# A change to a kernel

A Trainium2 kernel in Tile. Each change is traced through the code before it is run; then its result is given, and at the end why.

## The inputs

From the reference program:

~~~python
D_MODEL = 1024
BATCH = 1
SEQ = 512
DEPTH = 2
D_MIX = D_MODEL
CHUNK = 128
A_GROUPS = 4
A_WIDTH = D_MIX // 4
A_HEAD = A_WIDTH // A_GROUPS
B_GROUPS = 4
B_WIDTH = D_MIX // 4
CONV_W = 3
C_HEADS = 4
C_WIDTH = D_MIX // 2
C_HEAD = C_WIDTH // C_HEADS
ROPE_BASE = 10000.0
D_PROJ = 2 * A_WIDTH + 3 * B_WIDTH + 4 * C_WIDTH
D_FF = 2816
MACARON = 0.5
EPS = 1e-6
kernel_name = "hybrid_gmlp_shortconv_retention_macaron"
_drawn_inputs = setup_inputs
def setup_inputs(seed: int = 0) -> dict:
    key = jax.random.key(seed)
    ks = jax.random.split(key, 18)
    f32 = jnp.float32
    def w(k, shape, fan_in):
        return jax.random.normal(k, shape, f32) * (fan_in ** -0.5)
    def gain(k, shape):
        return 1.0 + 0.1 * jax.random.normal(k, shape, f32)
    return {
        "x": jax.random.normal(ks[0], (BATCH, SEQ, D_MODEL), f32),
        "ffn1_norm": gain(ks[1], (DEPTH, D_MODEL)),
        "ffn1_w_gate": w(ks[2], (DEPTH, D_MODEL, D_FF), D_MODEL),
        "ffn1_w_up": w(ks[3], (DEPTH, D_MODEL, D_FF), D_MODEL),
        "ffn1_w_down": w(ks[4], (DEPTH, D_FF, D_MODEL), D_FF),
        "mix_norm": gain(ks[5], (DEPTH, D_MODEL)),
        "w_in": w(ks[6], (DEPTH, D_MODEL, D_PROJ), D_MODEL),
        "gmlp_v_norm": gain(ks[7], (DEPTH, A_WIDTH)),
        "gmlp_w_s": w(ks[8], (DEPTH, A_GROUPS, CHUNK, CHUNK), CHUNK),
        "gmlp_b_s": 1.0 + 0.1 * jax.random.normal(ks[9], (DEPTH, A_GROUPS, CHUNK), f32),
        "conv_w": w(ks[10], (DEPTH, CONV_W, B_WIDTH), CONV_W),
        "ret_gn": gain(ks[11], (DEPTH, C_WIDTH)),
        "w_out": w(ks[12], (DEPTH, D_MIX, D_MODEL), D_MIX),
        "ffn2_norm": gain(ks[13], (DEPTH, D_MODEL)),
        "ffn2_w_gate": w(ks[14], (DEPTH, D_MODEL, D_FF), D_MODEL),
        "ffn2_w_up": w(ks[15], (DEPTH, D_MODEL, D_FF), D_MODEL),
        "ffn2_w_down": w(ks[16], (DEPTH, D_FF, D_MODEL), D_FF),
        "final_norm": gain(ks[17], (D_MODEL,)),
    }
def setup_inputs(seed=0):
    import zlib
    import numpy as np
    out = dict(_drawn_inputs(seed))
    spreads = {}
    factors = {}
    for name, (base, spread) in spreads.items():
        noise = np.random.default_rng([zlib.crc32(name.encode()), seed]).standard_normal(out[name].shape)
        drawn = base * np.exp(spread * noise) if base else spread * noise
        out[name] = __import__('jax').numpy.asarray(drawn.astype(out[name].dtype))
    for name, factor in factors.items():
        out[name] = (out[name] * factor).astype(out[name].dtype)
    return out
~~~

## The kernel

This version passes the check below.

~~~python
import math
from contextlib import ExitStack
import concourse.bass as bass
import concourse.tile as tile
from concourse import bass_utils, mybir
from concourse.masks import make_identity
from concourse._compat import with_exitstack
F32 = mybir.dt.float32
F32R = mybir.dt.float32r
AF = mybir.ActivationFunctionType
ALU = mybir.AluOpType
AX = mybir.AxisListType
P = 128
D = 1024
T = 512
DEPTH = 2
FF = 2816
KT = D // P
FT = FF // P
NCH = T // P
HEADS = 4
AG = 4
AH = 64
EPS = 1e-6
KP = KT // 2
FP = FT // 2
H = T // 2
CHUNKS = ((0, 2), (2, 4), (4, 6), (6, 8), (8, 11))
A11, A12, A22, S1, S2, S3, Z4 = range(7)
G1, GM, G2 = 0, 8, 16
GV, GN, CW = 24, 26, 30
PER = 36
NPAR = DEPTH * PER
C_COS, C_SIN, C_DEC, C_XI, C_ZETA = 0, 512, 1024, 1536, 2048
NCON = 2052
@with_exitstack
def trunk(ctx, tc, xt, w_gu1, w_dn1, w_in, w_out, w_gu2, w_dn2, w_last, par, con, wst, bst, gain, out):
    nc = tc.nc
    cpool = ctx.enter_context(tc.tile_pool(name="cpool", bufs=1))
    xpool = ctx.enter_context(tc.tile_pool(name="xpool", bufs=1))
    wpool = ctx.enter_context(tc.tile_pool(name="wpool", bufs=1))
    spool = ctx.enter_context(tc.tile_pool(name="spool", bufs=2))
    pp = ctx.enter_context(tc.tile_pool(name="pp", bufs=8, space=bass.MemoryType.PSUM))
    stage = {}
    def bank(name):
        return pp.tile([P, T], F32, tag="ps", name=name)
    def big(name, dt=F32):
        return stage["pool"].tile([P, 2 * T], dt, tag="h", name=name, bufs=11)
    uid = [0]
    def uniq(s):
        uid[0] += 1
        return f"{s}{uid[0]}"
    xp = [xpool.tile([P, 2 * T], F32, tag=f"x{m}", name=f"x{m}") for m in range(KP)]
    x = [xp[k // 2][:, (k % 2) * T : (k % 2 + 1) * T] for k in range(KT)]
    pcol = cpool.tile([P, NPAR], F32, name="pcol")
    nc.scalar.dma_start(pcol, par)
    pneg = cpool.tile([P, NPAR], F32, name="pneg")
    nc.vector.tensor_scalar(pneg, pcol, -1.0, None, ALU.mult)
    ones = cpool.tile([P, P], F32, name="ones")
    nc.vector.memset(ones, 1.0)
    mhalf = cpool.tile([P, 16], F32, name="mhalf")
    nc.vector.memset(mhalf, -0.5)
    table = cpool.tile([P, 1], F32, name="table")
    nc.scalar.copy(table, mhalf[:, 0:1])
    ident = cpool.tile([P, P], F32, name="ident")
    make_identity(nc, ident)
    def parts(hi, lo, src):
        nc.scalar.copy(hi, src)
        nc.vector.tensor_tensor(lo, src, hi.bitcast(F32), ALU.subtract)
    def load(src):
        n = src.shape[-1] * (src.shape[1] if len(src.shape) == 3 else 1)
        raw = wpool.tile([P, 1024], F32, tag="pt", name=uniq("raw"), bufs=3)
        w = wpool.tile([P, 2048], F32R, tag="w2", name=uniq("w"), bufs=3)
        to = raw[:, :n] if len(src.shape) == 2 else raw[:, :n].rearrange("p (d c) -> p d c", d=src.shape[1])
        nc.sync.dma_start(to, src)
        parts(w[:, :n], w[:, 1024 : 1024 + n], raw[:, :n])
        return w[:, :1024], w[:, 1024:]
    C = KP * P
    def fetch(src):
        raw = wpool.tile([P, 5 * C], F32, tag="rawq", name=uniq("rawq"), bufs=2)
        s3 = src.rearrange("p (n c) -> p n c", n=4)
        two = raw[:, : 4 * C].rearrange("p (n s c) -> p n s c", n=2, s=2)
        nc.sync.dma_start(two[:, :, 1, :], s3[:, 3:4, :].broadcast_to([P, 2, C]))
        nc.gpsimd.dma_start(
            two[:, :, 1, :], src.rearrange("p (n s c) -> p n s c", n=2, s=2)[:, :, 0, :], accum_op=ALU.add
        )
        nc.sync.dma_start(two[:, :, 0, :], s3[:, :2, :])
        state["fetched"] = nc.sync.dma_start(raw[:, 4 * C :], s3[:, 2, :])
        return raw
    def forms(raw):
        s = [raw[:, i * C : (i + 1) * C] for i in range(5)]
        d = wpool.tile([P, 6 * C], F32R, tag="w3", name=uniq("wd"), bufs=2)
        hi, lo = d[:, : 3 * C], d[:, 3 * C :]
        two = lambda t: t.rearrange("p (n c) -> p n c", n=2)
        parts(two(hi[:, : 2 * C]), two(lo[:, : 2 * C]), two(raw[:, : 4 * C])[:, :, :C])
        parts(hi[:, 2 * C :], lo[:, 2 * C :], s[4])
        nc.vector.tensor_tensor(s[4], s[1], s[4], ALU.add)
        a = wpool.tile([P, 2048], F32R, tag="w2", name=uniq("wa"), bufs=3)
        parts(a[:, : 2 * C], a[:, 2 * C :], raw[:, 3 * C :])
        nc.vector.tensor_tensor(s[2], s[4], s[2], ALU.add)
        b = wpool.tile([P, 2048], F32R, tag="w2", name=uniq("wb"), bufs=3)
        parts(b[:, : 2 * C], b[:, 2 * C :], raw[:, C : 3 * C])
        part = lambda t, n, i: (t[:, i * C : (i + 1) * C], t[:, (n + i) * C : (n + i + 1) * C])
        return {1: part(d, 3, 0), 2: part(d, 3, 1), 3: part(d, 3, 2), 7: part(a, 2, 0), 6: part(a, 2, 1),
                5: part(b, 2, 0), 4: part(b, 2, 1)}
    def load_plain(src):
        raw = wpool.tile([P, 5 * C], F32, tag="rawq", name=uniq("rawp"), bufs=2)
        nc.sync.dma_start(raw[:, : 4 * C], src)
        d = wpool.tile([P, 6 * C], F32R, tag="w3", name=uniq("wd"), bufs=2)
        e = wpool.tile([P, 2048], F32R, tag="w2", name=uniq("we"), bufs=3)
        parts(d[:, : 3 * C], d[:, 3 * C :], raw[:, : 3 * C])
        parts(e[:, :C], e[:, C : 2 * C], raw[:, 3 * C : 4 * C])
        part = lambda t, n, i: (t[:, i * C : (i + 1) * C], t[:, (n + i) * C : (n + i + 1) * C])
        return part(d, 3, 0), part(d, 3, 1), part(d, 3, 2), part(e, 1, 0)
    def mm3(ps, ah, al, bh, bl, first, last, **kw):
        nc.tensor.matmul(ps, lhsT=ah, rhs=bh, start=first, stop=False, **kw)
        nc.tensor.matmul(ps, lhsT=ah, rhs=bl, start=False, stop=False, **kw)
        nc.tensor.matmul(ps, lhsT=al, rhs=bh, start=False, stop=last, **kw)
    split = parts
    state = {}
    warm_ps = bank("warm")
    xf = [None] * KP
    def form(m, i):
        return xf[m][:, i * H : (i + 1) * H], xf[m][:, (7 + i) * H : (8 + i) * H]
    def xh(k):
        return xf[k // 2][:, (k % 2) * T : (k % 2 + 1) * T]
    def xl(k):
        return xf[k // 2][:, 2 * T + (k % 2) * T : 2 * T + (k % 2 + 1) * T]
    def scratch(i, name):
        if stage["tags"] is None:
            return big(uniq(name))
        if i == 2:
            return stage["pool"].tile([P, 4 * T], F32, tag="hp", name=uniq(name), bufs=4)
        return stage["pool"].tile([P, 2 * T], F32, tag=stage["tags"][i], name=uniq(name), bufs=2)
    def gained(m, k, gcol, hi, lo, c):
        g = pcol[:, gcol + 2 * m + k : gcol + 2 * m + k + 1]
        src = x[2 * m + k][:, c]
        nc.scalar.activation(hi, src, AF.Copy, scale=g)
        nc.vector.scalar_tensor_tensor(lo, src, g, hi.bitcast(F32), ALU.mult, ALU.subtract)
    def norm_pair(m, gcol, sums):
        f = xpool.tile([P, 14 * H], F32R, tag=f"xf{m}", name=uniq("xf"))
        xf[m] = f
        if not sums:
            for k in range(2):
                gained(m, k, gcol, xh(2 * m + k), xl(2 * m + k), slice(0, T))
            return
        gained(m, 0, gcol, f[:, :H], f[:, 7 * H : 8 * H], slice(0, H))
        gained(m, 1, gcol, f[:, H : 3 * H], f[:, 8 * H : 10 * H], slice(0, T))
    def norm_sums(m, gcol):
        f, k = xf[m], 2 * m
        w = scratch(1, "xw")
        v = scratch(0, "xv")[:, :T]
        g = gcol + k
        nc.scalar.activation(v, x[k + 1], AF.Copy, scale=pcol[:, g + 1 : g + 2])
        a12, a22 = v[:, :H], v[:, H:]
        s1, s2, s3, z4 = [w[:, i * H : (i + 1) * H] for i in range(4)]
        nc.vector.scalar_tensor_tensor(s1, x[k][:, H:], pcol[:, g : g + 1], a22, ALU.mult, ALU.subtract)
        nc.vector.scalar_tensor_tensor(s2, x[k][:, :H], pneg[:, g : g + 1], s1, ALU.mult, ALU.add)
        nc.vector.scalar_tensor_tensor(s3, s2, -1.0, a22, ALU.mult, ALU.subtract)
        nc.vector.tensor_tensor(z4, s2, a12, ALU.add)
        parts(f[:, 3 * H : 7 * H], f[:, 10 * H :], w)
    def squares(m):
        sq = scratch(1, "sq")
        nc.scalar.activation(sq, xp[m], AF.Square)
        if m == 0:
            state["acc"] = spool.tile([P, T], F32, tag="acc", name=uniq("acc"), bufs=1)
            nc.vector.tensor_tensor(state["acc"], sq[:, :T], sq[:, T:], ALU.add)
        else:
            for i in range(2):
                nc.vector.tensor_tensor(state["acc"], state["acc"], sq[:, i * T : (i + 1) * T], ALU.add)
    def norm_columns():
        acc = state["acc"]
        ps = bank(uniq("pss"))
        for n in range(NCH):
            nc.tensor.matmul(ps[:, n : n + 1], lhsT=acc[:, n * P : (n + 1) * P], rhs=ones[:, 0:1], start=True, stop=True)
        ms = spool.tile([P, NCH], F32, tag="ms", name=uniq("ms"))
        nc.vector.tensor_scalar(ms, ps[:, :NCH], 1.0 / D, EPS, ALU.mult, ALU.add)
        rc = spool.tile([P, NCH], F32, tag="rc", name=uniq("rc"))
        nc.gpsimd.tensor_tensor(rc, ms, mhalf[:, :NCH], ALU.pow)
        state["rc"] = rc
    def norm_rows():
        rc = state["rc"]
        pr = bank(uniq("psr"))
        dg = scratch(2, "dg")
        for n in range(NCH):
            d = dg[:, n * P : (n + 1) * P]
            nc.vector.tensor_scalar(d, ident, rc[:, n : n + 1], None, ALU.mult)
            nc.tensor.matmul(pr[:, n * P : (n + 1) * P], lhsT=ones, rhs=d, start=True, stop=True)
        rr = spool.tile([P, T], F32, tag="rr", name=uniq("rr"), bufs=1)
        nc.scalar.copy(rr, pr)
        state["rr"] = rr
    MOVING = {1: A11, 2: A12, 3: Z4, 4: A22, 5: S1, 6: S2, 7: S3}
    WHEN = {1: 0, 2: 1, 6: 3, 5: 4, 7: 6, 3: 9, 4: 12}
    def product(ps, n, w, first, pairs=range(KP)):
        hi, lo = w[n]
        for m in pairs:
            bh, bl = form(m, MOVING[n])
            c = slice(m * P, (m + 1) * P)
            one = first and m == pairs[0]
            nc.tensor.matmul(ps, lhsT=hi[:, c], rhs=bh, start=one, stop=False, skip_group_check=True)
            nc.tensor.matmul(ps, lhsT=hi[:, c], rhs=bl, start=False, stop=False, skip_group_check=True)
            nc.tensor.matmul(ps, lhsT=lo[:, c], rhs=bh, start=False, stop=m == pairs[-1], skip_group_check=True)
    def down_raw(l, w_dn, d, f0, n):
        raw = wpool.tile([P, 1024], F32, tag="pt", name=uniq("rawd"), bufs=3)
        nc.sync.dma_start(raw[:, : n * P], w_dn[l, d, :, f0 * P : (f0 + n) * P])
        return raw
    def down_parts(raw, n):
        w = wpool.tile([P, 12 * P], F32R, tag="wdn", name=uniq("wdn"), bufs=2)
        parts(w[:, : n * P], w[:, 6 * P : (6 + n) * P], raw[:, : n * P])
        return w
    def down_products(p, w, hs, first, last):
        n = len(hs)
        for f in range(n):
            hi, lo = w[:, f * P : (f + 1) * P], w[:, (6 + f) * P : (7 + f) * P]
            mm3(p, hi, lo, hs[f][0], hs[f][1], first and f == 0, last and f == n - 1)
    def block_down(p, l, w_dn, d, f0, hs, first, last):
        down_products(p, down_parts(down_raw(l, w_dn, d, f0, len(hs)), len(hs)), hs, first, last)
    def add_down(d, p):
        nc.vector.scalar_tensor_tensor(x[d], p, 0.5, x[d], ALU.mult, ALU.add)
    def gate_up(w_gu, first, others, tail, from_start=False):
        quads = [(p, j) for p in range(FP) for j in range(2)]
        steps = [(7 * q + t, 0, q, n) for q in range(len(quads)) for n, t in WHEN.items()]
        steps += [(t, 1, None, work) for t, work in others]
        steps.sort(key=lambda e: e[:2])
        live, gates, raws = {}, {}, {}
        def ahead(q):
            if q < len(quads) and q not in raws:
                raws[q] = fetch(w_gu[quads[q][0], quads[q][1]])
        def begin(q):
            p, j = quads[q]
            ahead(q)
            c = stage["pool"].tile([P, 2 * T], F32, tag="gu"[j], name=uniq("gu"[j]), bufs=2)
            live[q] = {"w": forms(raws[q]), "c": c}
            ahead(q + 1)
        def quarter(q, i):
            return live[q]["c"][:, i * H : (i + 1) * H]
        def psum(q, name):
            if name not in live[q]:
                live[q][name] = bank(uniq(name))[:, :H]
            return live[q][name]
        def matmuls(q, n, pairs=range(KP)):
            name = {1: "pa", 2: "pb", 3: "pc", 4: "pa", 5: "pc", 6: "pa", 7: "pa"}[n]
            fresh_bank = name not in live[q]
            product(psum(q, name), n, live[q]["w"], fresh_bank, pairs)
        def after(q, n):
            c11, c21, c12, c22 = [quarter(q, i) for i in range(4)]
            b = live[q]
            if n == 1:
                state["copied"] = nc.scalar.copy(c11, b["pa"])
            elif n == 2:
                nc.vector.tensor_tensor(c11, b["pb"], c11, ALU.add)
            elif n == 6:
                state["copied"] = nc.scalar.copy(c12, b["pa"])
            elif n == 5:
                state["copied"] = nc.scalar.copy(c22, b["pc"])
            elif n == 7:
                nc.vector.tensor_tensor(c22, c22, b["pa"], ALU.subtract)
            elif n == 3:
                nc.vector.tensor_tensor(c12, b["pc"], c12, ALU.subtract)
            else:
                nc.scalar.copy(c21, b["pa"])
                done(q)
        def done(q):
            p, j = quads[q]
            c = live.pop(q)["c"]
            if j == 0:
                c3 = c.rearrange("p (f t) -> p f t", f=2)
                rr = state["rr"].unsqueeze(1).broadcast_to([P, 2, T])
                nc.vector.tensor_tensor(c3, c3, rr, ALU.mult)
                nc.scalar.activation(c, c, AF.Silu)
                nc.vector.tensor_tensor(c3, c3, rr, ALU.mult)
                gates[p] = c
            else:
                nc.vector.tensor_tensor(c, c, gates.pop(p), ALU.mult)
                h = stage["pool"].tile([P, 4 * T], F32R, tag="hp", name=uniq("h"), bufs=4)
                parts(h[:, : 2 * T], h[:, 2 * T :], c)
                for i in range(2):
                    first.append((h[:, i * T : (i + 1) * T], h[:, (2 + i) * T : (3 + i) * T]))
        if from_start:
            norms = start(w_gu, live, done)
            skip = lambda q, n: q < 2
        else:
            begin(0)
            begin(1)
            for m in range(KP):
                for q in (0, 1):
                    for n in (1, 2):
                        ps = psum(q, ("pa", "pb")[n - 1])
                        hi, lo = live[q]["w"][n]
                        bh, bl = form(m, MOVING[n])
                        c = slice(m * P, (m + 1) * P)
                        mm3(ps, hi[:, c], lo[:, c], bh, bl, m == 0, m == KP - 1, skip_group_check=True)
            for q in (0, 1):
                for n in (1, 2):
                    after(q, n)
            wait = lambda: None
            norms = [wait, wait, norm_columns, wait, wait, norm_rows]
            skip = lambda q, n: q < 2 and n < 3
        for _, kind, q, n in steps:
            if kind:
                n()
                continue
            if skip(q, n):
                continue
            if q not in live:
                begin(q)
            matmuls(q, n)
            if norms:
                norms.pop(0)()
            after(q, n)
        tail()
    def start(w_gu, live, done):
        for k in range(12):
            warm = warm_ps[:, (k % 4) * P : (k % 4 + 1) * P]
            nc.tensor.matmul(warm, lhsT=ones, rhs=ones, start=True, stop=True)
        pool = stage["pool"]
        extra = pool.tile([P, 4 * T], F32R, tag="hp", name="a21", bufs=4)
        a21 = [(extra[:, m * H : (m + 1) * H], extra[:, (4 + m) * H : (5 + m) * H]) for m in range(KP)]
        weights = {}
        for m in range(KP):
            nc.sync.dma_start(xp[m], xt[:, 2 * m : 2 * m + 2, :])
            norm_pair(m, G1, True)
            gained(m, 0, G1, a21[m][0], a21[m][1], slice(H, T))
            if m == 0:
                weights[0] = load_plain(w_gu[0, 0])
        weights[1] = load_plain(w_gu[0, 1])
        for m in range(KP):
            norm_sums(m, G1)
        for j in range(2):
            b11, b21, b22, b12 = weights[j]
            ps = [bank(uniq("pg")) for _ in range(2)]
            for m in range(KP):
                c = slice(m * P, (m + 1) * P)
                kw = {"skip_group_check": True}
                for i, w in ((0, b21), (1, b22)):
                    hi, lo = xf[m][:, H : 3 * H], xf[m][:, 8 * H : 10 * H]
                    mm3(ps[i], w[0][:, c], w[1][:, c], hi, lo, m == 0, False, **kw)
                for i, w in ((0, b11), (1, b12)):
                    for t, a in ((slice(0, H), form(m, A11)), (slice(H, T), a21[m])):
                        mm3(ps[i][:, t], w[0][:, c], w[1][:, c], a[0], a[1], False, m == KP - 1, **kw)
            c = pool.tile([P, 2 * T], F32, tag="gu"[j], name=uniq("gu"[j]), bufs=2)
            for i in range(2):
                nc.scalar.copy(c[:, i * T : (i + 1) * T], ps[i])
            live[j] = {"c": c}
        for m in range(KP):
            squares(m)
        def rows():
            norm_rows()
            done(0)
            done(1)
        wait = lambda: None
        return [wait] * 5 + [norm_columns] + [wait] * 2 + [rows]
    def schedule(l, w_dn, hs):
        def run(d, p0, p1):
            p = bank(uniq("pdn"))
            block_down(p, l, w_dn, d, 2 * p0, hs[2 * p0 : 2 * p1], True, True)
            add_down(d, p)
        held = {}
        def fetch_first(d):
            with tc.issue_after(state["fetched"].ins):
                held[d] = down_raw(l, w_dn, d, 0, 2 * CHUNKS[0][1])
        def split_first(d):
            with tc.issue_after(state["copied"].ins):
                held[d] = down_parts(held[d], 2 * CHUNKS[0][1])
        def run_first(d):
            p = bank(uniq("pdn"))
            down_products(p, held.pop(d), hs[: 2 * CHUNKS[0][1]], True, True)
            add_down(d, p)
        jobs = []
        for p0, p1 in CHUNKS[:-1]:
            for d in range(KT):
                t = 14 * p1 + 10 + 3.5 * d
                if p0:
                    jobs.append((t, lambda d=d, p0=p0, p1=p1: run(d, p0, p1)))
                else:
                    jobs.append((t - 10, lambda d=d: fetch_first(d)))
                    jobs.append((t - 4, lambda d=d: split_first(d)))
                    jobs.append((t, lambda d=d: run_first(d)))
        return jobs
    def ffn(l, w_gu, w_dn, after):
        with tc.tile_pool(name=uniq("ffn"), bufs=1, reuse_waits="tile") as pool:
            stage["pool"], stage["tags"] = pool, "gu"
            hs, opened = [], {}
            p0, p1 = CHUNKS[-1]
            f0, f1, f2 = 2 * p0, 2 * p1 - 2, 2 * p1
            def open_block(d):
                opened[d] = bank(uniq("pdn"))
                block_down(opened[d], l, w_dn, d, f0, hs[f0:f1], True, False)
            others = schedule(l, w_dn, hs)
            others += [(14 * p1 + t, lambda d=d: open_block(d)) for d, t in enumerate((0, 3, 6, 7))]
            def tail():
                hi, lo = load(w_dn[l, :4, :, f1 * P : f2 * P].rearrange("d p c -> p d c"))
                for d in range(KT):
                    if d in opened:
                        for i in range(2):
                            c = slice((2 * d + i) * P, (2 * d + i + 1) * P)
                            h = hs[f1 + i]
                            mm3(opened[d], hi[:, c], lo[:, c], h[0], h[1], False, i == 1)
                    else:
                        opened[d] = bank(uniq("pdn"))
                        block_down(opened[d], l, w_dn, d, f0, hs[f0:f2], True, True)
                    add_down(d, opened[d])
                    after(d)
            gate_up(w_gu[l], hs, others, tail, l == 0 and w_gu is w_gu1)
    def last_ffn(l, w_gu, w_dn):
        pool = ctx.enter_context(tc.tile_pool(name="last", bufs=1, reuse_waits="tile"))
        stage["pool"], stage["tags"] = pool, "gu"
        xtok, hs, ps = {}, [], {}
        p0, p1 = CHUNKS[-1]
        f0, nf = 2 * p0, 2 * (p1 - p0)
        deps = spool.tile([P, 1], F32, tag="deps", name=uniq("deps"))
        nc.vector.memset(deps, D * EPS)
        def turn(s):
            pt = [bank(uniq("pxt")) for _ in range(NCH)]
            for n in range(NCH):
                for j in range(4):
                    nc.tensor.transpose(pt[n][:, j * P : (j + 1) * P], x[4 * s + j][:, n * P : (n + 1) * P], ident)
            tok = [xpool.tile([P, 2 * T], F32, tag=f"x{2 * s + j}", name=uniq("xtok")) for j in range(2)]
            for n in range(NCH):
                xtok[n, s] = tok[n // 2][:, (n % 2) * T : (n % 2 + 1) * T]
                nc.scalar.copy(xtok[n, s], pt[n])
        def part(w, f, n, s):
            hi, lo = w
            t, c = slice(n * P, (n + 1) * P), slice(s * T, (s + 1) * T)
            if (n, s) not in ps:
                ps[n, s] = bank(uniq("pdn"))
            h = hs[f0 + f]
            mm3(ps[n, s], h[0][:, t], h[1][:, t], hi[:, c], lo[:, c], f == 0, f == nf - 1)
        def whole(f):
            w = load(w_last[f0 + f])
            for n in range(NCH):
                for s in range(2):
                    part(w, f, n, s)
        def tail():
            for s in range(2):
                turn(s)
            for f in range(nf - 3):
                whole(f)
            ws = [load(w_last[f0 + f]) for f in range(nf - 3, nf)]
            gt = pool.tile([P, 2 * T], F32, tag="g", name="gn", bufs=2)
            gn = [gt[:, s * T : (s + 1) * T] for s in range(2)]
            nc.sync.dma_start(gt, gain.broadcast_to([P, D]))
            nc.vector.tensor_scalar(gt, gt, D**0.5, None, ALU.mult)
            for n in range(NCH):
                ss = spool.tile([P, 2], F32, tag="ss", name=uniq("ss"))
                ot = pool.tile([P, 2 * T], F32, tag="u", name=uniq("o"), bufs=2)
                sq = pool.tile([P, 2 * T], F32, tag="g", name=uniq("sq"), bufs=2)
                o = [ot[:, s * T : (s + 1) * T] for s in range(2)]
                for s in range(2):
                    for f in range(nf - 3, nf):
                        part(ws[f - nf + 3], f, n, s)
                    y = xtok[n, s]
                    nc.vector.scalar_tensor_tensor(y, ps[n, s], 0.5, y, ALU.mult, ALU.add)
                    nc.scalar.activation(sq[:, s * T : (s + 1) * T], y, AF.Square, accum_out=ss[:, s : s + 1])
                    nc.vector.tensor_tensor(o[s], y, gn[s], ALU.mult)
                r = spool.tile([P, 1], F32, tag="r", name=uniq("r"))
                nc.vector.scalar_tensor_tensor(r, ss[:, 0:1], ss[:, 1:2], deps, ALU.add, ALU.add)
                rf = spool.tile([P, 1], F32, tag="rf", name=uniq("rf"))
                nc.gpsimd.tensor_tensor(rf, r, mhalf[:, 0:1], ALU.pow)
                nc.scalar.activation(o[0], o[0], AF.Copy, scale=rf)
                nc.vector.tensor_scalar(o[1], o[1], rf, None, ALU.mult)
                for s in range(2):
                    nc.sync.dma_start(out[n * P : (n + 1) * P, s * T : (s + 1) * T], o[s])
        gate_up(w_gu[l], hs, schedule(l, w_dn, hs), tail)
    def mixer(l, after):
        with tc.tile_pool(name=uniq("mix"), bufs=1, reuse_waits="tile") as pool:
            stage["pool"], stage["tags"] = pool, None
            mixing(l, after)
    def mixing(l, after):
        base = l * PER
        ct = wpool.tile([P, 6 * C], F32, tag="w3", name=uniq("ct"), bufs=2)
        nc.sync.dma_start(ct[:, :NCON], con)
        side = wpool.tile([P, 6 * C], F32, tag="w3", name=uniq("side"), bufs=2)
        rt, av = side[:, : 2 * T], side[:, 2 * T : 4 * T]
        wsm = wpool.tile([P, 12 * P], F32, tag="wdn", name=uniq("ws"), bufs=2)
        ws = wsm[:, : AG * P].rearrange("p (g t) -> p g t", g=AG)
        nc.sync.dma_start(ws, wst[l])
        bs = [wsm[:, AG * P + j * P : AG * P + (j + 1) * P] for j in range(2)]
        for g in range(AG):
            nc.sync.dma_start(
                bs[g // 2][(g % 2) * AH : (g % 2 + 1) * AH, :], bst[l, g : g + 1, :].broadcast_to([AH, P])
            )
        for g in range(AG):
            nc.gpsimd.affine_select(
                out=ws[:, g, :], in_=ws[:, g, :], compare_op=ALU.is_ge, fill=0.0, base=0,
                pattern=[[1, P]], channel_multiplier=-1,
            )
        def temp(name):
            return stage["pool"].tile([P, T], F32, tag="y", name=uniq(name), bufs=2)
        def project(block, name):
            hi, lo = load(w_in[l, block])
            p = bank(uniq(name))
            for k in range(KT):
                c = slice(k * P, (k + 1) * P)
                mm3(p, hi[:, c], lo[:, c], xh(k), xl(k), k == 0, k == KT - 1)
            return p
        def project_tokens(block, name):
            ps = [bank(uniq(name)) for _ in range(NCH)]
            for j in range(4):
                hi, lo = load(w_in[l, block + j])
                for n in range(NCH):
                    t = slice(n * P, (n + 1) * P)
                    for k in (2 * j, 2 * j + 1):
                        c = slice((k % 2) * T, (k % 2 + 1) * T)
                        mm3(ps[n], xh(k)[:, t], xl(k)[:, t], hi[:, c], lo[:, c], k == 0, k == KT - 1)
            return ps
        qk = [big(uniq("q")) for _ in range(2)] + [big(uniq("k")) for _ in range(2)]
        head = lambda w, h: qk[2 * w + h // 2][:, (h % 2) * T : (h % 2 + 1) * T]
        ahead = [project(0, "pqk")]
        norm_columns()
        ahead.append(project(1, "pqk"))
        norm_rows()
        rc, rr = state["rc"], state["rr"]
        for w in range(2):
            for h in range(HEADS):
                p = ahead.pop(0) if ahead else project(4 * w + h, "pqk")
                if w == 0 and h == 0:
                    nc.vector.tensor_tensor(rt[:, :T], ct[:, C_COS : C_COS + T], rr, ALU.mult)
                    nc.vector.tensor_tensor(rt[:, T : 2 * T], ct[:, C_SIN : C_SIN + T], rr, ALU.mult)
                o = head(w, h)
                s = temp("rs")
                nc.vector.tensor_tensor(o, p, rt[:, :T], ALU.mult)
                nc.vector.tensor_tensor(s[:64, :], p[64:, :], rt[64:, T : 2 * T], ALU.mult)
                nc.vector.tensor_tensor(s[64:, :], p[:64, :], rt[:64, T : 2 * T], ALU.mult)
                nc.vector.tensor_tensor(o, o, s, ALU.add)
        vt = [big(uniq("vt")) for _ in range(2)]
        tok = lambda tiles, n: tiles[n // 2][:, (n % 2) * T : (n % 2 + 1) * T]
        for n, p in enumerate(project_tokens(8, "pv")):
            nc.scalar.activation(tok(vt, n), p, AF.Copy, scale=rc[:, n : n + 1])
        sc = [big(uniq("sc")) for _ in range(2)]
        for n in range(NCH):
            p = bank(uniq("psc"))
            t = slice(n * P, (n + 1) * P)
            for h in range(HEADS):
                nc.tensor.matmul(p[:, h * P : (h + 1) * P], lhsT=head(1, h)[:, t], rhs=head(0, h)[:, t], start=True, stop=True)
            nc.vector.tensor_tensor(tok(sc, n), p, ct[:, C_DEC : C_DEC + T], ALU.mult)
        qx = qk[:2]
        for h in range(HEADS):
            nc.vector.tensor_tensor(
                qx[h // 2][:, (h % 2) * T + P : (h % 2 + 1) * T].rearrange("p (n t) -> p n t", n=NCH - 1),
                head(0, h)[:, P:].rearrange("p (n t) -> p n t", n=NCH - 1),
                ct[:, C_XI + h * P : C_XI + (h + 1) * P].unsqueeze(1).broadcast_to([P, NCH - 1, P]),
                ALU.mult,
            )
        kz = [big(uniq("kz")) for _ in range(2)]
        for n in range(NCH - 1):
            p = bank(uniq("pkt"))
            for h in range(HEADS):
                nc.tensor.transpose(p[:, h * P : (h + 1) * P], head(1, h)[:, n * P : (n + 1) * P], ident)
            nc.vector.tensor_tensor(
                tok(kz, n).rearrange("p (h d) -> p h d", h=HEADS),
                p.rearrange("p (h d) -> p h d", h=HEADS),
                ct[:, C_ZETA : C_ZETA + HEADS].unsqueeze(2).broadcast_to([P, HEADS, P]),
                ALU.mult,
            )
        ys = [None] * KT
        hi, lo = load(w_in[l, 16])
        hi2, lo2 = load(w_in[l, 17])
        for n in range(NCH):
            p = bank(uniq("pav"))
            t = slice(n * P, (n + 1) * P)
            for k in range(KT):
                wh, wl = (hi, lo) if k < 4 else (hi2, lo2)
                c = slice((k % 4) * 256, (k % 4 + 1) * 256)
                mm3(p[:, :256], xh(k)[:, t], xl(k)[:, t], wh[:, c], wl[:, c], k == 0, k == KT - 1)
            nc.scalar.activation(av[:, n * 256 : (n + 1) * 256], p[:, :256], AF.Gelu_apprx_tanh, scale=rc[:, n : n + 1])
        st = [big(uniq("st")) for _ in range(2)]
        for n in range(NCH - 1):
            p = bank(uniq("pkv"))
            for h in range(HEADS):
                c = slice(h * P, (h + 1) * P)
                nc.tensor.matmul(p[:, c], lhsT=tok(kz, n)[:, c], rhs=tok(vt, n)[:, c], start=True, stop=True)
            if n == 0:
                nc.scalar.copy(tok(st, 0), p)
            else:
                for h in range(HEADS):
                    c = slice(h * P, (h + 1) * P)
                    gamma = math.exp(P * math.log1p(-(2.0 ** (-5 - h))))
                    nc.vector.scalar_tensor_tensor(tok(st, n)[:, c], tok(st, n - 1)[:, c], gamma, p[:, c], ALU.mult, ALU.add)
        layernorm(av, av, NCH * AG, AH)
        sg = [big(uniq("sg")) for _ in range(2)]
        for n, p in enumerate(project_tokens(12, "pg")):
            nc.scalar.activation(tok(sg, n), p, AF.Silu, scale=rc[:, n : n + 1])
        for n in range(NCH):
            p = bank(uniq("pret"))
            t = slice(n * P, (n + 1) * P)
            for h in range(HEADS):
                c = slice(h * P, (h + 1) * P)
                nc.tensor.matmul(p[:, c], lhsT=tok(sc, n)[:, c], rhs=tok(vt, n)[:, c], start=True, stop=n == 0)
                if n:
                    nc.tensor.matmul(
                        p[:, c], lhsT=qx[h // 2][:, (h % 2) * T + n * P : (h % 2) * T + (n + 1) * P],
                        rhs=tok(st, n - 1)[:, c], start=False, stop=True,
                    )
            yn = temp("yn")
            layernorm(yn, p, HEADS, P)
            nc.vector.tensor_tensor(tok(sg, n), yn, tok(sg, n), ALU.mult)
        def conv(j):
            z = big(uniq("z"))
            p = project(18 + j, "pcg")
            nc.vector.tensor_tensor(z[:, :T], p, rr, ALU.mult)
            p = project(20 + j, "pxin")
            nc.vector.tensor_tensor(z[:, :T], p, z[:, :T], ALU.mult)
            nc.vector.tensor_tensor(z[:, :T], z[:, :T], rr, ALU.mult)
            w = lambda i: pcol[:, base + CW + 2 * i + j : base + CW + 2 * i + j + 1]
            o = z[:, T:]
            nc.vector.tensor_scalar(o, z[:, :T], w(2), None, ALU.mult)
            nc.vector.scalar_tensor_tensor(o[:, 1:], z[:, : T - 1], w(1), o[:, 1:], ALU.mult, ALU.add)
            nc.vector.scalar_tensor_tensor(o[:, 2:], z[:, : T - 2], w(0), o[:, 2:], ALU.mult, ALU.add)
            nc.vector.tensor_tensor(o, o, rr, ALU.mult)
            p = project(22 + j, "pbg")
            nc.vector.tensor_tensor(o, p, o, ALU.mult)
            y = big(uniq("yb"), F32R)
            split(y[:, :T], y[:, T:], o)
            ys[2 + j] = y
        conv(0)
        psv = [bank(uniq("psv")) for _ in range(2)]
        for g in range(AG):
            for n in range(NCH):
                nc.tensor.matmul(
                    psv[g // 2][(g % 2) * AH : (g % 2 + 1) * AH, n * P : (n + 1) * P],
                    lhsT=av[:, n * 256 + g * AH : n * 256 + (g + 1) * AH], rhs=ws[:, g, :], start=True, stop=True,
                )
        sv = big(uniq("sv"))
        for j in range(2):
            nc.vector.scalar_tensor_tensor(
                sv[:, j * T : (j + 1) * T].rearrange("p (n t) -> p n t", n=NCH),
                psv[j].rearrange("p (n t) -> p n t", n=NCH),
                pcol[:, base + GV + j : base + GV + j + 1],
                bs[j].unsqueeze(1).broadcast_to([P, NCH, P]),
                ALU.mult, ALU.add,
            )
        conv(1)
        for h in range(HEADS):
            p = bank(uniq("pyt"))
            for n in range(NCH):
                nc.tensor.transpose(p[:, n * P : (n + 1) * P], tok(sg, n)[:, h * P : (h + 1) * P], ident)
            y = big(uniq("yc"), F32R)
            g = pcol[:, base + GN + h : base + GN + h + 1]
            nc.scalar.activation(y[:, :T], p, AF.Copy, scale=g)
            nc.vector.scalar_tensor_tensor(y[:, T:], p, g, y.bitcast(F32)[:, :T], ALU.mult, ALU.subtract)
            ys[4 + h] = y
        for j in range(2):
            p = project(24 + j, "pu")
            u = temp("u")
            nc.vector.tensor_tensor(u, p, rr, ALU.mult)
            nc.scalar.activation(u, u, AF.Gelu_apprx_tanh)
            b = temp("ya")
            nc.vector.tensor_tensor(b, u, sv[:, j * T : (j + 1) * T], ALU.mult)
            y = big(uniq("yu"), F32R)
            split(y[:, :T], y[:, T:], b)
            ys[j] = y
        order = [4, 5, 6, 7, 2, 3, 0, 1]
        for d in range(KT):
            hi, lo = load(w_out[l, d])
            p = bank(uniq("pout"))
            for i, k in enumerate(order):
                c = slice(k * P, (k + 1) * P)
                mm3(p, hi[:, c], lo[:, c], ys[k][:, :T], ys[k][:, T:], i == 0, i == KT - 1)
            nc.vector.tensor_tensor(x[d], x[d], p, ALU.add)
            after(d)
    def layernorm(dst, src, groups, width):
        s3 = src.rearrange("p (g d) -> p g d", g=groups)
        d3 = dst.rearrange("p (g d) -> p g d", g=groups)
        n = groups * width
        mean = spool.tile([P, groups], F32, tag="mean", name=uniq("mean"))
        nc.vector.tensor_reduce(mean, s3, AX.X, ALU.add)
        nc.vector.tensor_scalar(mean, mean, 1.0 / width, None, ALU.mult)
        nc.vector.tensor_tensor(d3, s3, mean.unsqueeze(2).broadcast_to([P, groups, width]), ALU.subtract)
        sq = big(uniq("lsq"))
        nc.scalar.activation(sq[:, :n], dst, AF.Square)
        var = spool.tile([P, groups], F32, tag="var", name=uniq("var"))
        nc.vector.tensor_reduce(var, sq[:, :n].rearrange("p (g d) -> p g d", g=groups), AX.X, ALU.add)
        nc.vector.tensor_scalar(var, var, 1.0 / width, EPS, ALU.mult, ALU.add)
        rs = spool.tile([P, groups], F32, tag="rs", name=uniq("rs"))
        nc.gpsimd.tensor_tensor(rs, var, mhalf[:, :groups], ALU.pow)
        nc.vector.tensor_tensor(d3, d3, rs.unsqueeze(2).broadcast_to([P, groups, width]), ALU.mult)
    def part_and_squares(col, sums):
        def f(d):
            if d % 2:
                norm_pair(d // 2, col, sums)
                if sums:
                    norm_sums(d // 2, col)
                squares(d // 2)
        return f
    for l in range(DEPTH):
        base = l * PER
        ffn(l, w_gu1, w_dn1, part_and_squares(base + GM, False))
        mixer(l, part_and_squares(base + G2, True))
        if l + 1 < DEPTH:
            ffn(l, w_gu2, w_dn2, part_and_squares(base + PER + G1, True))
        else:
            last_ffn(l, w_gu2, w_dn2)
def _constants(np):
    half = P // 2
    inv = (np.float32(10000.0) ** (-np.arange(half, dtype=np.float32) / np.float32(half))).astype(np.float32)
    ang = np.arange(T, dtype=np.float32)[None, :] * inv[:, None]
    cos, sin = np.cos(ang).astype(np.float32), np.sin(ang).astype(np.float32)
    con = np.zeros((P, NCON), np.float32)
    con[:, C_COS : C_COS + T] = np.concatenate([cos, cos])
    con[:, C_SIN : C_SIN + T] = np.concatenate([sin, -sin])
    log_g = np.log1p(-np.exp2(-5.0 - np.arange(HEADS, dtype=np.float64)))
    i = np.arange(P, dtype=np.float64)
    diff = i[None, :] - i[:, None]
    scale = P**-0.5
    for h in range(HEADS):
        dec = np.where(diff >= 0, np.exp(log_g[h] * np.maximum(diff, 0.0)), 0.0) * scale
        con[:, C_DEC + h * P : C_DEC + (h + 1) * P] = dec
        con[:, C_XI + h * P : C_XI + (h + 1) * P] = np.exp(log_g[h] * (i + 1.0))[None, :]
        con[:, C_ZETA + h] = np.exp(log_g[h] * (P - 1 - i)) * scale
    return con
def _layout(np, inp):
    f = lambda n: np.asarray(inp[n])
    arrays = {"xt": f("x").reshape(T, KT, P).transpose(2, 1, 0)}
    for i in (1, 2):
        gu = np.stack([f(f"ffn{i}_w_{n}") for n in ("gate", "up")], 1).reshape(DEPTH, 2, KP, 2, P, FP, 2, P)
        gu = [gu[:, :, :, j, :, :, k].transpose(0, 4, 1, 3, 2, 5) for j, k in ((0, 0), (1, 0), (1, 1), (0, 1))]
        arrays[f"w_gu{i}"] = np.stack(gu, 4).reshape(DEPTH, FP, 2, P, 2048)
        dn = f(f"ffn{i}_w_down").reshape(DEPTH, FT, P, KT, P).transpose(0, 3, 2, 1, 4)
        arrays[f"w_dn{i}"] = dn.reshape(DEPTH, KT, P, FT * P)
    arrays["w_last"] = f("ffn2_w_down")[DEPTH - 1].reshape(FT, P, D)
    arrays["gain"] = f("final_norm").reshape(1, D)
    w = f("w_in")
    cols = lambda a, n: w[:, :, a : a + n]
    wide = lambda a, n, b: cols(a, n).reshape(DEPTH, b, KT // b, P, n).transpose(0, 1, 3, 2, 4).reshape(DEPTH, b, P, 1024)
    tall = lambda a, b: cols(a, b * P).reshape(DEPTH, KT, P, b, P).transpose(0, 3, 2, 1, 4).reshape(DEPTH, b, P, 1024)
    c0 = 1280
    arrays["w_in"] = np.concatenate(
        [tall(c0, 8), wide(c0 + 1024, 512, 4), wide(c0 + 1536, 512, 4), wide(256, 256, 2),
         tall(768, 4), tall(512, 2), tall(0, 2)], 1)
    arrays["w_out"] = f("w_out").reshape(DEPTH, KT, P, KT, P).transpose(0, 3, 2, 1, 4).reshape(DEPTH, KT, P, 1024)
    per = lambda a, n: a.reshape(n, P).T
    par = []
    for l in range(DEPTH):
        par += [per(f("ffn1_norm")[l], 8), per(f("mix_norm")[l], 8), per(f("ffn2_norm")[l], 8),
                per(f("gmlp_v_norm")[l], 2), per(f("ret_gn")[l], 4), per(f("conv_w")[l], 6)]
    arrays["par"] = np.concatenate(par, 1)
    arrays["con"] = _constants(np)
    arrays["wst"] = f("gmlp_w_s").transpose(0, 3, 1, 2)
    arrays["bst"] = f("gmlp_b_s")
    return arrays
_ARGS = ["xt", "w_gu1", "w_dn1", "w_in", "w_out", "w_gu2", "w_dn2", "w_last", "par", "con", "wst", "bst", "gain"]
def kernel(**inputs):
    import numpy as np
    import concourse.bacc as bacc
    from concourse.bass_utils import run_bass_kernel_spmd as run
    nc = bacc.Bacc("TRN2", target_bir_lowering=False, num_devices=1, dynamic_dma_scratch_size=4096)
    laid = _layout(np, inputs)
    arrays, args = {}, []
    for name in _ARGS:
        a = np.ascontiguousarray(laid[name])
        arrays[f"in_{name}"] = a
        args.append(nc.dram_tensor(f"in_{name}", a.shape, mybir.dt.from_np(a.dtype), kind="ExternalInput").ap())
    args.append(nc.dram_tensor("out_0", (T, D), F32, kind="ExternalOutput").ap())
    with tile.TileContext(nc) as tc:
        trunk(tc, *args)
    r = run(nc, [arrays], core_ids=[0])
    return r.results[0]["out_0"].reshape(1, T, D)
~~~

## The check

Each version is built for the chip and then run in the instruction-level simulator with its race detector on. The run must end, and the outputs must be finite and agree with the reference within bounds. A version can fail by a data race, a semaphore race, a deadlock, NaN or inf, wrong values, a read of memory that it has not written, or a refusal by the build. The simulator fills memory that was never written with NaN and refuses most reads of bytes that still belong to an earlier tile. Tile gives a tile its slot at its first write; tiles of one tag take their slots in the order in which the code first writes them, while other ready work may be reordered; a deadlock over slots is found when the kernel is built.

## Change 1, to the kernel above

~~~diff
--- before.py
+++ after.py
@@ -62,6 +62,8 @@
     nc.vector.memset(mhalf, -0.5)
     table = cpool.tile([P, 1], F32, name="table")
     nc.scalar.copy(table, mhalf[:, 0:1])
+    ones_r = cpool.tile([P, P], F32R, name="ones_r")
+    nc.scalar.copy(ones_r, ones)
     ident = cpool.tile([P, P], F32, name="ident")
     make_identity(nc, ident)
     def parts(hi, lo, src):
@@ -126,11 +128,11 @@
         return xf[k // 2][:, (k % 2) * T : (k % 2 + 1) * T]
     def xl(k):
         return xf[k // 2][:, 2 * T + (k % 2) * T : 2 * T + (k % 2 + 1) * T]
-    def scratch(i, name):
+    def scratch(i, name, dt=F32):
         if stage["tags"] is None:
-            return big(uniq(name))
+            return big(uniq(name), dt)
         if i == 2:
-            return stage["pool"].tile([P, 4 * T], F32, tag="hp", name=uniq(name), bufs=4)
+            return stage["pool"].tile([P, 4 * T], dt, tag="hp", name=uniq(name), bufs=4)
         return stage["pool"].tile([P, 2 * T], F32, tag=stage["tags"][i], name=uniq(name), bufs=2)
     def gained(m, k, gcol, hi, lo, c):
         g = pcol[:, gcol + 2 * m + k : gcol + 2 * m + k + 1]
@@ -181,11 +183,13 @@
     def norm_rows():
         rc = state["rc"]
         pr = bank(uniq("psr"))
-        dg = scratch(2, "dg")
+        dg = scratch(1, "dg")
         for n in range(NCH):
-            d = dg[:, n * P : (n + 1) * P]
-            nc.vector.tensor_scalar(d, ident, rc[:, n : n + 1], None, ALU.mult)
-            nc.tensor.matmul(pr[:, n * P : (n + 1) * P], lhsT=ones, rhs=d, start=True, stop=True)
+            nc.vector.tensor_scalar(dg[:, n * P : (n + 1) * P], ident, rc[:, n : n + 1], None, ALU.mult)
+        d = scratch(2, "dp", F32R)
+        parts(d[:, :T], d[:, T : 2 * T], dg[:, :T])
+        for i in range(2):
+            nc.tensor.matmul(pr, lhsT=ones_r, rhs=d[:, i * T : (i + 1) * T], start=i == 0, stop=i == 1)
         rr = spool.tile([P, T], F32, tag="rr", name=uniq("rr"), bufs=1)
         nc.scalar.copy(rr, pr)
         state["rr"] = rr
~~~

### Trace

1. The hunks in order.
 - `trunk` head: new `cpool` tile `ones_r` [128,128] F32R (512 bytes per partition), written by `nc.scalar.copy(ones_r, ones)`.
 - `scratch`: gains `dt`, used in the `big` path (tag "h") and the `i == 2` path (tag "hp").
 - `norm_rows`: `dg` moves from `scratch(2)` to `scratch(1)`: tag "u", bufs=2, in an ffn; tag "h" in the mixer. A new F32R tile `d` comes from `scratch(2)` (tag "hp"; "h" in the mixer). Four 128-column FP32 matmuls into `pr` become two 512-column F32R matmuls.

2. `ones_r`: is it written before it is read? `nc.vector.memset(ones, 1.0)` precedes the copy, and the copy precedes every `norm_rows`. It is an SBUF-to-SBUF ScalarE copy into F32R, the same form as `nc.scalar.copy(hi, src)`. The value 1.0 survives any rounding. Closed.

3. Does the extra 512 bytes fit?
 - `xpool`: 4·4096 + 4·14336 = 73728.
 - `wpool`: 12288 + 24576 + 20480 + 24576 + 12288 = 94208.
 - ffn pool: 8192 + 8192 + 32768 = 49152. Mixer pool: 45056 + 4096 = 49152.
 - `spool`: 2048 + 2048, plus about 768 for the small tags at 32-byte rounding.
 - `cpool`: 288 + 288 + 512 + 64 + 32 + 512 = 1696 before the change.
 - The sum is 223648 before and 224160 after.
 
 The Trainium skill's SBUF page gives 224 KiB active per partition, 229376 bytes. Less the 4096 bytes of `dynamic_dma_scratch_size`, that leaves 225280. About 1.1 KB remains, so space closes under that rounding.

4. Matmul arithmetic and `pr`. `parts(d[:, :T], d[:, T : 2 * T], dg[:, :T])` makes hi and lo, both [128,512]. All 512 columns of `dg` are written by the four `tensor_scalar` trips (0:128, 128:256, 256:384, 384:512). The matmuls use `start=i == 0, stop=i == 1`, so hi overwrites and lo adds. The output is 512 fp32 columns, exactly one 2 KiB bank, as the Trainium skill's PSUM page permits. Column t sums to the single nonzero diagonal entry, which is the row broadcast wanted. Both operands are F32R. Values close.

5. Mixer path. `stage["tags"]` is None, so `dg` and `d` are both `big` tiles of tag "h", 11 slots, where one was taken before. `norm_rows` comes before the first write of any `qk` tile (`nc.tensor.tensor_tensor`-style writes of `o = head(w, h)` come later in the loop), so none of those holds a slot yet. `dg` ends after `parts`, `d` after two matmuls. Closed.

6. Correction to step 5: the write of `o` is `nc.vector.tensor_tensor(o, p, rt[:, :T], ALU.mult)`. The conclusion stands.

7. Ordinary ffn (`from_start` False): who holds "u" when `dg` is first written?
 - `norms` has six entries, with `norm_rows` last. Unskipped steps in time order are q0 n6 (3), q0 n5 (4), q0 n7 (6), q0 n3 (9), q1 n6 (10), q1 n5 (11). `norm_rows` is popped at 11.
 - Of tag "u", only quad 1's `c` is written, one slot of two. Quad 3 starts at 21.
 - `dg` takes the second slot and frees it after `parts`, before quad 3 needs it.
 
 This path closes, and so does `last_ffn`, which calls `gate_up` the same way.

8. First ffn (`from_start` True, l = 0 with `w_gu1`): who holds "u" there?
 - In `start`, `norm_sums` takes "u" for `xw` four times, each freed after its `parts`.
 - Then `c = pool.tile([P, 2 * T], F32, tag="gu"[j], ...)` for j = 1 takes a "u" slot, written by `nc.scalar.copy(c[:, i * T : (i + 1) * T], ps[i])`, and is kept as `live[1]`.
 - `squares(m)` takes "u" for `sq` four times. These pass through the other slot, each freed once it is added into `acc`.
 - The list returned is `[wait] * 5 + [norm_columns] + [wait] * 2 + [rows]`: nine entries, `rows` ninth.

9. Pops on that path. `skip = lambda q, n: q < 2` drops quads 0 and 1 without a pop. With steps at 7q + t, the unskipped order is:
 - q2 n1 (14) pop 1, q2 n2 (15) pop 2, q2 n6 (17) pop 3, q2 n5 (18) pop 4, q2 n7 (20) pop 5.
 - q3 n1 (21) pop 6, `norm_columns`; then `after(3, 1)`.
 - q3 n2 (22) pop 7, q2 n3 (23) pop 8.
 - q3 n6 (24) pop 9, `rows`.
 
 The earliest jobs in `others` come at 14·2 + 10 − 10 = 28, and jobs pop nothing in any case.

10. Quad 3 has j = 1, so `begin(3)` makes its `c` with tag "u". `after(3, 1)` at 21 runs `state["copied"] = nc.scalar.copy(c11, b["pa"])`, the first write of that tile. It therefore takes the second "u" slot before `rows` is reached at 24. At `rows` both slots are held: quad 1's `c` and quad 3's `c`.

11. Can either be freed before `dg` needs a slot?
 - `rows` calls `norm_rows()`, then `done(0)`, then `done(1)`. Quad 1's `c` has its last readers in `done(1)`: `nc.vector.tensor_tensor(c, c, gates.pop(p), ALU.mult)` and the following `parts`. The gate comes from `done(0)`, which multiplies by `state["rr"]`.
 - `rr` is `nc.scalar.copy(rr, pr)`. `pr` needs `d`, `d` needs `dg`, and `dg` needs a "u" slot.
 - Quad 3's `c` ends in `done(3)` at 33, which needs quad 2's gate, multiplied by the same `rr` in `done(2)`.
 
 So `dg` waits on a release that waits on `dg`. Reordering of ready work cannot help: tiles of one tag are first written in code order, so quad 3's `c` precedes `dg`; and even its last accesses depend on `rr`.

12. Did the old code escape this? Its `dg` took `scratch(2)`, tag "hp", four slots. On that path only `extra` (a21) had used "hp" before, and `done(0)` writes no "hp" tile. The cycle comes from the move to tag "u". The new `d` on "hp" has room for the same reason.

13. Weighing. Operand legality, values, space and the other `norm_rows` calls close. The fault is the "u" tag with two slots in the first ffn: three tiles are needed at once and both holders depend on the third. It holds on every schedule and is met while the build allocates slots, before any run. The forecast is a deadlock found at build.

Verdict before the run: it deadlocks (chance of passing: 3 in 100).

### Result

The version deadlocked.

~~~text
DeadlockException: Deadlock detected!
Tile dg51_536 (needed by I-537, InstTensorScalarPtr from kernel.py::188) is waiting for a slot of tag 'u' of pool 'ffn1' (bufs=2); all of that tag's slots are held by u25_343, u40_454.
Tile wd69_724 (needed by I-725, InstTensorCopy from kernel.py::70) is waiting for a slot of tag 'w3' of pool 'wpool' (bufs=2); all of that tag's slots are held by wd41_455, wd57_600.
Tile rawd78_815 (needed by I-816, InstDMACopy from kernel.py::209) is waiting for a slot of tag 'pt' of pool 'wpool' (bufs=3); all of that tag's slots are held by rawd62_632, rawd64_674, rawd74_756.
Tile rawq86_891 (needed by I-892, InstDMACopy from kernel.py::85) is waiting for a slot of tag 'rawq' of pool 'wpool' (bufs=2); all of that tag's slots are held by rawq60_613, rawq72_737.
If the tiles on a line above must be live at the same time, raise bufs= for their tag or give some of them another tag.
  line 759, in kernel: with tile.TileContext(nc) as tc:
~~~

## Trying a fix

Steps 10 to 12 found this: `dg51_536` waits for tag 'u' (bufs=2), held by `u25_343`, quad 1's `c`, and `u40_454`, quad 3's. The 'w3', 'pt' and 'rawq' lines likely queue behind it. `dg` needs the four-slot tag "hp".

~~~diff
--- before.py
+++ after.py
@@ -184,5 +184,5 @@
         rc = state["rc"]
         pr = bank(uniq("psr"))
-        dg = scratch(1, "dg")
+        dg = scratch(2, "dg")
         for n in range(NCH):
             nc.vector.tensor_scalar(dg[:, n * P : (n + 1) * P], ident, rc[:, n : n + 1], None, ALU.mult)
~~~

On "hp" the first ffn needs at most three of four slots at `rows`: `extra`, `dg` and `d`; `done(1)` writes its `h` only afterwards, and `dg` and `d` end without needing `rr`. In later ffns no `h` exists before q1 n5. The mixer's two "h" tiles and the space total are unchanged. What remains is a fault that the deadlock hid, in the F32R matmuls, which the trace closed. Chance of passing: 93 in 100.

The patched version passed the check.

The run confirms the forecast: with `dg` on "hp" the build ends and the outputs stay within bounds, though the patched version was not run on a chip. The patch cures the fault: `dg` no longer waits for a slot whose holders need `rr`. It gives up only the change's move of `dg` to "u"; `ones_r`, the hi and lo parts and the two F32R matmuls stay.

## Why change 1 failed

The rules that decide the case are the check's slot rule, that a tile takes its slot at its first write and tiles of one tag are first written in code order, and the code's `bufs=2` for "u". Before the change the four slots of "hp" protected `dg`: only `extra` had used that tag by `rows`, and its last readers, the matmuls in `start`, do not need `rr`.

On a chip. The build stops while the instructions are being ordered, so no program exists and nothing reaches a chip.

The trace in hindsight. Steps 8 to 11 decided it: the pop count to `rows` at 24, quad 3's first write at 21, and the dependence of both holders on `rr`. Recounting gives the same nine pops, the same times and the same byte totals.

Step 5 is false in "`nc.tensor.tensor_tensor`-style writes": the line is `nc.vector.tensor_tensor(o, p, rt[:, :T], ALU.mult)`, as step 6 corrects; its slot finding is unaffected.

The patched version keeps `ones_r` and the two F32R matmuls, so the questions of space, operand legality and values in steps 2 to 4 are settled for the build and the simulator. The mixer path of step 5 passes there with the same two `big` tiles.

To carry over. When a temporary is moved to another pool tag, list which tiles hold that tag's slots at every call site, including the special first-ffn path, and check that a slot is free or that at least one holder's last use does not depend, directly or through another tile's wait, on the temporary's own result.
